# A change to a kernel

A Trainium2 kernel in raw Bass. Each change is traced through the code before it is run; then its result is given, and at the end why.

## The inputs

From the reference program:

~~~python
D_MODEL = 1024
BATCH = 1
SEQ = 256
DEPTH = 2
HEAD_DIM = 64
DIFF_W = (D_MODEL * 3 // 8)
DELTA_W = (D_MODEL * 3 // 8)
CONV_CH = D_MODEL - DIFF_W - DELTA_W
DIFF_HEADS = DIFF_W // HEAD_DIM
DIFF_DIM = HEAD_DIM // 2
DELTA_HEADS = DELTA_W // HEAD_DIM
CONV_WIDTH = 31
SHORT_CONV = 3
CHUNK = 64
Q_BLOCK = 128
D_FF = 4 * D_MODEL
IN_W = 2 * CONV_CH + 3 * DIFF_W + 4 * DELTA_W + 4 * DELTA_HEADS
NORM_EPS = 1e-6
GRID_W = 64
CTX_LEN = 256
N_MIXERS = 2
N_MLA_LAYERS = (DEPTH + N_MIXERS - 1) // N_MIXERS
N_POOL_LAYERS = DEPTH // N_MIXERS
MLA_HEADS = 8
QK_NOPE_DIM = 128
QK_ROPE_DIM = 64
V_HEAD_DIM = 128
Q_LORA_RANK = 384
KV_LORA_RANK = 256
MLA_IN_DIM = Q_LORA_RANK + KV_LORA_RANK + QK_ROPE_DIM
ROPE_THETA = 10000.0
POOL_WINDOWS = (2, 4, 8, 16)
N_POOL_GROUPS = 4
POOL_GROUP_DIM = D_MODEL // N_POOL_GROUPS
PEER_HEADS = 8
PEER_N_KEYS = 128
PEER_N_EXPERTS = PEER_N_KEYS * PEER_N_KEYS
PEER_QUERY_DIM = 256
PEER_HALF = PEER_QUERY_DIM // 2
PEER_TOPK = 16
def setup_inputs(seed=0):
    out = dict(first_inputs(seed))
    for name, value in second_inputs(seed + 1).items():
        if name != "x":
            out[name + "_2"] = value
    return out
def setup_inputs(seed=0):
    import zlib
    import numpy as np
    out = dict(_drawn_inputs(seed))
    spreads = {}
    factors = {'conv_ln_b': 4.242,
     'ctx_2': 8.0,
     'c_ctx_2': 6.676,
     'b_mod_2': 3.368,
     'mla_w_in_2': 2.962,
     'mla_q_norm_2': 8.0,
     'mla_kv_norm_2': 8.0,
     'mla_w_uq_2': 5.65,
     'mla_w_ukv_2': 2.893,
     'mla_w_o_2': 2.788,
     'pool_scale_2': 5.185}
    for name, (base, spread) in spreads.items():
        noise = np.random.default_rng([zlib.crc32(name.encode()), seed]).standard_normal(out[name].shape)
        drawn = base * np.exp(spread * noise) if base else spread * noise
        out[name] = jnp.asarray(drawn.astype(out[name].dtype))
    for name, factor in factors.items():
        out[name] = (out[name] * factor).astype(out[name].dtype)
    return out
~~~

## The kernel

This version passes the check below. Parts that the changes do not touch are left out, as marked.

~~~python
from contextlib import ExitStack
import math
import numpy as np
import concourse.bass as bass
from concourse import mybir
F32 = mybir.dt.float32
F32R = mybir.dt.float32r
U32 = mybir.dt.uint32
BF16 = mybir.dt.bfloat16
ALU = mybir.AluOpType
ACT = mybir.ActivationFunctionType
AX = mybir.AxisListType
P = 128
S = 256
TB = S // P
D = 1024
KT = D // P
DEPTH = 2
HD = 64
CONV_CH, CONV_W = 256, 31
PADC = CONV_W // 2
DH, NMAP, DD = 6, 12, 32
GH = 6
PAIRS = GH // 2
CHUNK = 64
MATS = 2 * GH * TB
GRP = 2 * TB
BLOCKS = GH * CHUNK
F_FF = 4096
RING = 4
SLOT = 2048
SPLIT = KT * S + 4 * D
BANK = 512
NBANK = 4
CTX = 256
MH, NOPE, ROPE, VD = 8, 128, 64, 128
QR, KVR = 384, 256
NK = 128
PH, TOPK = 8, 16
HH = 2 * PH
WINDOWS = (2, 4, 8, 16)
ALPHA = (2.0 * DEPTH) ** 0.25
NEG = -3.4e38
MIX_SLOTS, FF_SLOTS = 2 + 12 + 4, F_FF // P
Z_SLOTS, Z_BANK, BD = 12, 4, 24 + 384
LAYER_SLOTS = MIX_SLOTS + FF_SLOTS
# ... lines 47 to 53 stand in the diff
MOD_CHUNKS = 3
MOD_OPS = KT * (MOD_CHUNKS + 1)
MOD_COLS = 48 + 16
MOD_EARLY = 10
MOD_END = (KT * (MOD_CHUNKS + 1) + MOD_CHUNKS + 1, KT * (2 * MOD_CHUNKS + 1) + MOD_CHUNKS + 1)
class Stream:
    def __init__(self):
        self.base, self.before, self.prior = {}, {}, {}
        g, loads, last = 0, [0] * RING, [None] * RING
        order = []
        for _ in range(DEPTH):
            order += [("mix", MIX_SLOTS), ("ff", FF_SLOTS)]
        peer = lambda l: [(f"qk{l}", QK_SLOTS), (f"early{l}", HALF_SLOTS), (f"exp{l}", EXP_SLOTS), (f"late{l}", HALF_SLOTS)]
        order += [("mla", MLA_SLOTS)] + peer(0) + [("pool", POOL_SLOTS)] + peer(1)
        self.order = order
        seen = {}
        for seg, n in order:
            rep = seen.get(seg, 0)
            seen[seg] = rep + 1
            if rep == 0:
                self.base[seg], self.before[seg] = g, list(loads)
            if rep == 1:
                self.per_layer = [a - b for a, b in zip(loads, self.before[seg])] if seg == "mix" else self.per_layer
            for pos in range(n):
                r = self.ring(seg, pos)
                if pos < RING:
                    self.prior[(seg, rep, pos)] = last[r]
                last[r] = g
                loads[r] += 1
                g += 1
    def ring(self, seg, pos):
        return (pos + (seg[:5] == "early") + FF_RING * (seg == "ff")) % RING
    def loaded(self, seg, pos, lay=None):
# ... lines 87 to 89 left out
    def used(self, seg, pos, lay=None):
# ... lines 91 to 93 left out
class Jobs:
    def __init__(self, jobs):
        self.n = len(jobs)
        self.at, self.who, self.nth = {}, [], []
# ... lines 98 to 107 left out
        self.read = {w: ctx.enter_context(nc.semaphore(f"{name}_bank_read_{w}")) for w in ("act", "dve")}
# ... lines 109 to 112 left out
    def give(self, pe, key, it=None):
# ... lines 114 to 116 left out
        if i >= NBANK:
            w = self.who[i - NBANK]
            pe.wait_ge(self.read[w], self._at(it, self.total[w], self.nth[i - NBANK]))
        return i % NBANK
    def take(self, eng, who, key, it=None):
# ... lines 122 to 125 left out
        return i % NBANK
# ... lines 127 to 130 left out
    def peek(self, eng, key, it=None):
        i = self.at[key]
        eng.wait_ge(self.filled, self._at(it, self.n, i + 1))
        return i % NBANK
# ... lines 135 to 138 left out
def layer_jobs():
# ... lines 140 to 166 left out
    j += [(("h2", i), "dve") for i in range(4)]
# ... lines 168 to 172 left out
    def at(self, n=None, it=None):
# ... lines 174 to 190 left out
class Arena:
    def __init__(self, t, off=0):
        self.t, self.off = t, off
    def take(self, *dims):
        n = math.prod(dims)
        v = self.t[:, self.off:self.off + n]
        self.off += n
        assert self.off <= self.t.shape[1], (self.off, self.t.shape)
# ... lines 199 to 207 left out
LATE_COLS = 11 * P + 456
COLUMNS = (-0.5, 1e-6, 1e-5, 1.0 / D, 1.0 / HD)
C_COL = 3 * P
C_LATE = C_COL + len(COLUMNS)
# ... lines 212 to 214 left out
C_DIST = C_LATE + LATE_COLS
C_COS = C_DIST + TB * S
C_SIN = C_COS + S
C_POOL = C_SIN + S
CONST = C_POOL + len(WINDOWS) * S
def constants():
# ... lines 221 to 253 left out
    cols = np.tile(np.array([COLUMNS]), (P, 1))
    t = np.arange(S)
    cnt = [np.tile(1.0 / (np.clip(t + w // 2, 0, S) - np.clip(t - w // 2, 0, S))[None, :], (P, 1)) for w in WINDOWS]
    in_chunk = lambda m: np.concatenate([mats[m][0:CHUNK, 0:CHUNK], mats[m][CHUNK:P, CHUNK:P]], 0)
    out = [mats[m] for m in MATRICES[:3]] + [cols] + [mats[m] for m in MATRICES[3:]] + [in_chunk(m) for m in CHUNKED]
    col = np.arange(6 * P)[None, :]
    out += [np.concatenate([np.arange(12)[None, :] == 2 * t + i // HD for t in range(6)], 1), i == col // HD]
    out += [np.zeros((P, C_DIST - C_SPREAD - 6 * P))]
    out += [dist, np.tile(np.cos(ang).T, (4, 1)), np.tile(np.sin(ang).T, (4, 1))] + cnt
    return np.concatenate([np.asarray(a, np.float32) for a in out], 1)
def alibi(n):
    c = 2 ** int(math.floor(math.log2(n)))
    pow2 = lambda m: [(2.0 ** (-8.0 / m)) ** (i + 1) for i in range(m)]
    return pow2(n) if c == n else pow2(c) + pow2(2 * c)[0::2][:n - c]
V_PRE, V_MLP, V_TAP, V_CB, V_LNW, V_LNB, V_SUB, V_DN, V_DT = 0, 8, 16, 78, 80, 82, 84, 85, 86
VCOLS = V_DT + 27
R_LAM, R_ALOG, R_DTB, R_INIT = 0, 128, 140, 152
RCOLS = 153
DVE_STEPS, POOL_STEPS, ACT_STEPS = 181, 23, 10
class Ctx:
    pass
def plan_memory(nc, ctx, k):
    start = -(-nc.sbuf_base // 32) * 32
    ring = ctx.enter_context(nc.sbuf_tensor("ring", [P, RING * SLOT], F32))
    k.sb = ctx.enter_context(nc.sbuf_tensor("sb", [P, 53200 - RING * SLOT], F32))
    k.alias = lambda name, at, n: nc.alloc_sbuf_tensor_at(name, [P, n], F32R, offset=start + 4 * (RING * SLOT + at), align_bytes=4)
    k.psum = [ctx.enter_context(nc.psum_tensor(f"bank{i}", [P, BANK], F32)) for i in range(8)]
    a = Arena(k.sb)
    k.ring = [ring[:, i * SLOT:(i + 1) * SLOT] for i in range(RING)]
    ring_r = k.alias("ring_r", -RING * SLOT, RING * SLOT)
    k.ring_r = [ring_r[:, i * SLOT:(i + 1) * SLOT] for i in range(RING)]
    k.x = a.take(TB, D)
    k.hT_r = shaped(k.alias("hT_r", a.off, KT * S)[:, :], KT, S)
    k.hT = a.take(KT, S)
    k.stat = a.take(16)
    k.zero = a.take(64).bitcast(BF16)
    k.zero_row = a.take(256).bitcast(BF16)
    k.const = a.take(C_POOL)
    k.c = {m: k.const[:, i * P:(i + 1) * P] if i < 3 else k.const[:, C_LATE + (i - 3) * P:C_LATE + (i - 2) * P]
           for i, m in enumerate(MATRICES)}
    k.cc = {m: k.const[:, C_CHUNKED + i * CHUNK:C_CHUNKED + (i + 1) * CHUNK] for i, m in enumerate(CHUNKED)}
    k.head_sum = shaped(k.const[:, C_SUM:C_SPREAD], 6, 12)
    k.head_spread = k.const[0:12, C_SPREAD:C_SPREAD + 6 * P]
    k.dist = shaped(k.const[:, C_DIST:C_COS], TB, S)
    k.cos, k.sin = k.const[:, C_COS:C_SIN], k.const[:, C_SIN:C_POOL]
    k.minus_half, k.eps6, k.eps5, k.inv_d, k.inv_hd = (k.const[:, C_COL + i:C_COL + i + 1] for i in range(5))
    k.free = a.off
    k.late = k.free - (C_POOL - C_LATE)
    b = Arena(k.sb, k.free)
    b.take(8 * MATS * P)
    flat = [k.sb[:, k.free + i * MATS * P:k.free + (i + 1) * MATS * P] for i in range(8)]
    stack = lambda at: shaped(k.sb[:, k.free + at:k.free + at + MATS * CHUNK], MATS, CHUNK)
    k.D2 = stack(0)
    k.AT, _, k.DM, k.DT, k.EB, k.E, k.A, k.AQT = (stack(11008 + i * MATS * CHUNK) for i in range(8))
    k.LT, k.Y = k.DM, k.DT
    k.T, k.TT = k.EB, k.E
    k.prob = k.sb[:, k.free:k.free + NMAP * TB * S].rearrange("p (m q k) -> p m q k", m=NMAP, q=TB)
    k.ATd = [shaped(flat[2][:, i * 512:(i + 1) * 512], TB, S) for i in range(2)]
    k.qkd = shaped(flat[2][:, 1024:1024 + 1536], 6, S)
    at = lambda i, n: k.sb[:, k.free + i:k.free + i + n]
    k.od, k.dv, k.od2 = (shaped(at(8704 + i * 768, 768), TB, 384) for i in range(3))
    k.raw = shaped(at(11008, 9 * 258), 9, 258)
    k.sq = shaped(at(14080, 1536), 6, S)
    k.rn = at(20224, S)[0:12, :]
    k.post = [at(i * D, D) for i in range(2)]
    k.diag_r = shaped(at(18432, TB * P), TB, P)
    k.csig = shaped(at(23296, 512), 2, S)
    k.nwT = shaped(at(6144, 1536), 2, TB, PAIRS, P)
    k.junk = [at(20480 + i * 512, 512) for i in range(4)]
    k.tmp512 = [at(22528 + i * 512, 512) for i in range(4)]
    k.ff_at = k.free
    k.ff_hi = k.free + MATS * P
# ... lines 326 to 331 left out
    k.mix_h = [shaped(k.alias(f"mix_h{i}", b.off + i * KT * S, KT * S)[:, :], KT, S) for i in range(2)]
    k.kbg, k.kdec, k.vb = b.take(2, TB, 384), b.take(2, TB, 384), b.take(2, TB, 384)
    mix_w = [k.alias(f"mix_w{i}", k.free + i * SLOT, SLOT)[:, :] for i in range(4)]
    k.mix_high = {i: mix_w[n % 4] for n, i in enumerate(SPLIT_MIX)}
    k.st = b.take(2, PAIRS, P)
    scan = b.take(768)
    k.qse, k.v = at(3072, 384), at(3456, 384)
    k.cpad = shaped(scan[:, 0:2 * (S + 2 * PADC)], 2, S + 2 * PADC)
    k.cacc = b.take(2, S)
    k.csq = k.cacc
    k.ba = b.take(TB, 24)
    k.ga = b.take(TB, GH * 2)
    k.gb = b.take(TB, GH * 2)
    k.ge = b.take(TB, GH * 2)
    k.g = b.take(TB, GH * 2)
    k.beta = b.take(TB, GH * 2)
    k.gsum_c = b.take(TB, 24)
    k.eg = b.take(TB, GH * 2)
    k.ekd = b.take(TB, GH * 2)
    k.beg = b.take(TB, GH * 2)
    k.gl = b.take(4, 6)
    k.mx = b.take(NMAP, TB)
    k.ssum = b.take(NMAP, TB)
    k.rsum = b.take(NMAP, TB)
    k.negA = b.take(12)
    k.lam = b.take(8)
    k.lprod = b.take(2, 32)
    k.sub = b.take(1)
    k.onorm = b.take(12)
    k.mod_at = b.off - (MOD_CHUNKS + 1) * SLOT
    k.vec = b.take(VCOLS)
    k.row = b.take(RCOLS)
    k.cin = b.take(16 + 96)
# ... lines 365 to 370 stand in the diff
def group_cols(v, tb, dr, hp):
    return v[:, tb, dr * GH + hp:dr * GH + hp + 5:2]
class Release:
    def __init__(self, k):
        self.k, self.owed = k, 0
    def owe(self):
        self.owed += 1
    def pay(self, ins):
        if self.owed:
            ins.then_inc(self.k.weights_used, self.owed)
            self.owed = 0
def slot(k, pe, seg, pos, lay=None):
    r = STREAM.ring(seg, pos)
    pe.wait_ge(k.weights_loaded[r], STREAM.loaded(seg, pos, lay))
    return k.ring[r]
def pe_transpose_x(k, pe, J, key, lay, n, rel=None):
    banks = [J.give(pe, (key, i), lay) for i in range(4)]
    for tb in range(TB):
        pe.wait_ge(k.h_scaled.sem, k.h_scaled.at(n + tb + 1, lay))
        for i in range(4):
            for kk in range(2):
                t = pe.matmul(k.psum[banks[i]][:, kk * S + tb * P:kk * S + (tb + 1) * P],
                              k.x[:, tb, (2 * i + kk) * P:(2 * i + kk + 1) * P], k.diag_r[:, tb, :], start=True, stop=True)
                if rel is not None:
# ... lines 395 to 403 stand in the diff
        if rel is not None:
            rel.pay(m)
def mix_split(lay, i):
    return lay * MIX_SPLITS + SPLIT_MIX.index(i) + 2
def dve_mix_low(k, v, lay, i):
    r = STREAM.ring("mix", 2 + i)
    v.wait_ge(k.w_high_ready, mix_split(lay, i))
    v.tensor_tensor(k.ring_r[r], k.ring[r], k.mix_high[i].bitcast(F32), ALU.subtract).then_inc(k.w_low_ready, 1)
def act_mix_high(k, a, lay, i):
    r = STREAM.ring("mix", 2 + i)
    a.wait_ge(k.weights_loaded[r], STREAM.loaded("mix", 2 + i, lay))
    a.activation(k.mix_high[i], k.ring[r], ACT.Copy).then_inc(k.w_high_ready, 1)
def pe_layer(k, pe, lay):
    J, c, ps, rel = k.J1, k.c, k.psum, Release(k)
    wait = lambda sig, n=None: pe.wait_ge(sig.sem, sig.at(n, lay))
    pe_transpose_x(k, pe, J, "h", lay, 0)
    J.evac(pe, ("h", 2), lay)
    J.evac(pe, ("h", 3), lay)
    slots = []
    for tb in range(TB):
        b = J.give(pe, ("bd", tb), lay)
        for kt in range(KT):
            if len(slots) < 2 and kt % 4 == 0:
                slots.append(slot(k, pe, "mix", kt // 4, lay))
            m = pe.matmul(ps[b][:, 0:BD], k.hT[:, kt, tb * P:(tb + 1) * P], slots[kt // 4][:, (kt % 4) * BD:(kt % 4 + 1) * BD],
                          start=kt == 0, stop=kt == KT - 1)
            if tb == 1 and kt == 3:
                m.then_inc(k.weights_used, 1)
        m.then_inc(J.filled, 1)
    rel.owe()
    def project(i, key):
        if i in SPLIT_MIX:
# ... lines 436 to 440 left out
        for half in range(1 if key == ("s", 4) else 2):
            for kt in range(KT):
                to, cols = ps[b][:, half * S:(half + 1) * S], slice(half * 1024 + kt * P, half * 1024 + (kt + 1) * P)
                if i in SPLIT_MIX:
                    m = pe_three(pe, to, (k.mix_high[i][:, cols], k.ring_r[r][:, cols]), (k.mix_h[0][:, kt, :], k.mix_h[1][:, kt, :]),
                                 kt == 0, kt == KT - 1)
                else:
                    m = pe.matmul(to, w[:, cols], k.hT[:, kt, :], start=kt == 0, stop=kt == KT - 1)
# ... lines 449 to 463 left out
    for hp in range(2):
        for ch in range(4):
            tb, par = ch // 2, ch % 2
            cols = k.g[:, tb, :].rearrange("p (d a h) -> p d a h", d=2, h=2)[:, :, :, hp]
            m = pe.matmul(ps[b][hp * 64:hp * 64 + 64, ch * 6:ch * 6 + 6], c["same"][:, par * 64:par * 64 + 64], cols,
# ... lines 469 to 662 left out
                    m = pe.matmul(ps[b][rows, p * P:(p + 1) * P], k.sT[:, p, tb * P + par * 64:tb * P + par * 64 + 64],
                                  k.st[:, dr, p, :], start=True, stop=True)
            m.then_inc(J.filled, 1)
        J.evac(pe, ("v", n), lay)
        if n < 3:
            for dr, (tb, par) in enumerate(where):
                rows = slice(par * 64, par * 64 + 64)
                b = J.give(pe, ("kv", n, dr), lay)
                for p in range(PAIRS):
                    m = pe.matmul(ps[b][:, p * P:(p + 1) * P], k.kdec[rows, dr, tb, p * P:(p + 1) * P],
                                  k.v[rows, p * P:(p + 1) * P], start=True, stop=True)
                m.then_inc(J.filled, 1)
        b = J.give(pe, ("ao", n), lay)
        for dr, (tb, par) in enumerate(where):
            rows = slice(par * 64, par * 64 + 64)
            for h in range(GH):
                m = pe.matmul(ps[b][rows, h * HD:(h + 1) * HD], k.AQT[rows, GH * groups().index((dr, tb)) + h, :],
                              k.v[rows, h * HD:(h + 1) * HD], start=True, stop=True)
        m.then_inc(J.filled, 1)
        if n == 0:
            wait(k.z_read)
        if n < 3:
            out_kt(OUT_ORDER[n])
    wait(k.conv_out)
    out_kt(OUT_ORDER[3])
    out_kt(OUT_ORDER[4]).then_inc(k.weights_used, 2)
    wait(k.o_ready)
    pe_transpose_heads(k, pe, J, "yx", k.o, lay)
    J.evac(pe, ("yx", 1), lay)
    out_kt(OUT_ORDER[5]).then_inc(k.weights_used, 1)
    for tb in range(TB):
# ... lines 694 to 700 stand in the diff
        X = k.FF
        pe.wait_ge(X.u_split, X.base(lay) + 1)
        J.evac(pe, ("h2", [J.at[("h2", i)] % NBANK for i in range(4)].index(0)), lay)
        hi, lo = (lambda kt: X.uh[0][:, kt * P:(kt + 1) * P]), (lambda kt: X.ring_r[0][:, kt * P:(kt + 1) * P])
        for kt in range(KT):
            if kt % 2 == 0:
                wait(k.h_high, kt // 2 + 1)
            for w in (hi, lo):
                pe.matmul(ps[0][:, 0:S], w(kt), X.hh[:, kt, :], start=(kt, w) == (0, hi), stop=False)
        for kt in range(KT):
            if kt % 2 == 0:
                J.evac(pe, ("h2", kt // 2), lay)
            m = pe.matmul(ps[0][:, 0:S], hi(kt), k.hT_r[:, kt, :], start=False, stop=kt == KT - 1)
        m.then_inc(X.up, 1)
    pe_experts(k, pe, FF_SLOTS, k.FF, lay, k.y_ff, first_up, by_block=True)
    if lay == 0:
        pe_mod(k, pe, J, "mod", lay, 0, MOD_COLS)
        J.evac(pe, "mod", lay)
def pe_mod(k, pe, J, key, lay, c0, c1):
    pe.wait_ge(k.mod_added, MOD_END[lay])
    b = J.give(pe, key, lay if key == "mod" else None)
    for t in range(c0, c1):
        chunk, at = (1 + t // 16, t % 16) if t < 48 else (0, t - 48)
        m = pe.matmul(k.psum[b][:, t - c0:t - c0 + 64], k.mod_sum[:, chunk, at * P:(at + 1) * P], k.c["ones"][:, 0:64], start=True, stop=True)
    m.then_inc(J.filled, 1)
def pe_transpose_heads(k, pe, J, key, src, lay):
    for i in range(2):
        b = J.give(pe, (key, i), lay)
        for kk in range(2 if i == 0 else 1):
            for tb in range(TB):
                m = pe.transpose(k.psum[b][:, kk * S + tb * P:kk * S + (tb + 1) * P],
                                 src[:, tb, (2 * i + kk) * P:(2 * i + kk + 1) * P], k.c["ident"])
        m.then_inc(J.filled, 1)
def pe_experts(k, pe, n, X, lay, done, first, late=None, before_last=None, by_block=False):
    ps = k.psum
# ... lines 736 to 785 left out
def dve_evac_h(k, v, J, key, col, lay):
    for i in (1, 3):
        b = J.take(v, "dve", (key, i), lay)
        for kk in range(2):
            kt = 2 * i + kk
            m = v.tensor_scalar(k.hT[:, kt, :], k.psum[b][:, kk * S:(kk + 1) * S], k.vec[:, col + kt:col + kt + 1], None, ALU.mult)
        m.then_inc(J.read["dve"], 1)
def dve_post(k, v, st, lay, which, acc, done):
    v.wait_ge(k.post_loaded, lay * 32 + 32)
    half_of = lambda t, half: t[:, half * 512:(half + 1) * 512]
    def weighted(tb):
        v.wait_ge(acc.sem, acc.at(tb + 1, lay))
        second = (which, tb) == (0, 1)
        for half in (0, 1) if second else (1, 0):
            if half == 0 or second:
                v.wait_ge(k.y_squares.sem, k.y_squares.at(4 * which + 2 * tb + half + 1, lay))
            v.tensor_tensor(k.tmp512[2 * tb + half], k.psum[4 + 2 * tb + half][:, :], half_of(k.post[which], half), ALU.mult)\
             .then_inc(k.y_weighted.sem, 1)
    def added(tb):
# ... lines 805 to 809 left out
    if which == 0:
        for tb in range(TB):
            weighted(tb)
            added(tb)
    else:
        for step in (weighted, added):
# ... lines 816 to 828 left out
def dve_experts(k, v, seg, n, X, lay, factor, static=False, squared=False, aside=None):
# ... lines 830 to 902 left out
def dve_layer(k, v, sd, lay):
    J, c, ps = k.J1, k.c, k.psum
# ... lines 905 to 1033 left out
        for at, t, n in spans:
# ... lines 1035 to 1048 left out
    for name, to, E in (("kk", k.A, k.EB), ("qk", k.AQT, k.AQT)):
# ... lines 1050 to 1155 left out
    for i in range(4):
        wait(k.h_high, i + 1)
        b = J.take(v, "dve", ("h2", i), lay)
# ... lines 1159 to 1185 left out
def act_squares_x(k, a, lay, n, parts, done=None, at=None):
# ... lines 1187 to 1192 left out
def act_evac_h(k, a, J, key, col, lay):
    for i in (0, 2):
        b = J.take(a, "act", (key, i), lay)
        for kk in range(2):
            kt = 2 * i + kk
            m = a.activation(k.hT[:, kt, :], k.psum[b][:, kk * S:(kk + 1) * S], ACT.Copy, scale=k.vec[:, col + kt:col + kt + 1])
        m.then_inc(J.read["act"], 1)
def act_y_squares(k, a, lay, which, tb, acc):
    a.wait_ge(acc.sem, acc.at(tb + 1, lay))
    for half in range(2):
# ... lines 1203 to 1205 left out
        a.activation(k.junk[i], k.psum[4 + i][:, :], ACT.Square, scale=D ** -0.5,
                     accum_out=k.stat[:, 2 + i:3 + i]).then_inc(k.y_squares.sem, 1)
def act_evac_mod(k, a, J, key, lay, c0, c1):
    b = J.take(a, "act", key, lay if key == "mod" else None)
    a.activation(k.mod_raw[:, lay, c0:c1], k.psum[b][:, 0:c1 - c0], ACT.Copy).then_inc(J.read["act"], 1)
def act_layer(k, a, lay):
    J, ps = k.J1, k.psum
# ... lines 1213 to 1341 left out
    for i in range(4):
        b = J.peek(a, ("h2", i), lay)
# ... lines 1344 to 1363 left out
def act_experts(k, a, seg, n, X, lay, func, static=False, squared=False):
# ... lines 1365 to 1368 left out
    def tile(i, u, last=False):
        j = base + i * 4 + (u + 1)
        a.wait_ge(X.up, j)
        a.activation(X.r[u % 2], k.psum[u][:, 0:S], func).then_inc(X.acted, 1)
# ... lines 1373 to 1392 left out
    J, c = k.J1, k.c
# ... lines 1394 to 1435 left out
def sp_layers(k, sp):
# ... lines 1437 to 1439 left out
    def used(pos, lay, seg="mix"):
# ... lines 1441 to 1445 left out
    sp.dma_start(k.const[:, C_LATE:C_POOL], k.dram["const"][:, C_LATE:C_POOL]).then_inc(k.const_loaded, 16)
    for lay in range(DEPTH):
# ... lines 1448 to 1484 left out
SCORES, SCORE_BANK = 4, 4
# ... lines 1486 to 1529 left out
def plan_memory2(k):
# ... lines 1531 to 1533 left out
    b.take(SPLIT - (b.off - k.late))
# ... lines 1535 to 1539 left out
    k.exp_at = b.off
    hot = b.take(1024)
    k.hot.append(shaped(hot, 2, 4, P))
    work = b.off
# ... lines 1544 to 1546 left out
    k.zq_at = m.off
    k.zq, k.zkv, k.kr = m.take(3, S), m.take(2, TOK), m.take(TOK)
    k.zsq_at = m.off
# ... lines 1550 to 1552 left out
    k.kn_at = m.off
# ... lines 1554 to 1556 left out
    k.p_at = m.off
# ... lines 1558 to 1560 left out
    high = lambda name, at, n: k.alias(name, at, n)[:, :]
# ... lines 1562 to 1569 left out
    n = Arena(k.sb, m.off)
    assert n.off + 4 * D <= k.mod_at + SLOT
    k.gbc, k.lng, k.lnb, k.diag = n.take(D), n.take(D), n.take(D), n.take(8, P)
    k.ptmp = [k.diag.rearrange("p a b -> p (a b)")[:, i * 512:(i + 1) * 512] for i in range(2)]
    r = Arena(k.sb, work)
    k.qT = r.take(HH, S)
    k.s = r.take(TB, HH, NK)
    k.s2 = r.take(TB, 4, NK)
    k.val, k.ixf = r.take(TB, HH, TOPK), r.take(TB, HH, TOPK)
    k.ix = r.take(TB, HH, TOPK).bitcast(U32)
    k.cand, k.cand2 = (r.take(TB, 2, CANDS) for _ in range(2))
    k.decode = [r.take(TB, PH // 2, TOPK) for _ in range(3)]
    k.top, k.posa, k.posb = (r.take(TB, PH, TOPK) for _ in range(3))
    k.pos, k.pa_, k.pb_ = (r.take(TB, PH, TOPK).bitcast(U32) for _ in range(3))
    k.keys = r.take(SLOT)
    k.eq = r.take(TB, PH // 2, TOPK * TOPK)
    k.gsum = r.take(TB, PH // 2)
    k.sel = r.take(TB, 3, PH, TOPK)
    k.early = r.take(EARLY_SELECT, S)
    k.early2 = [k.sb[:, k.late + KT * S + i * S:k.late + KT * S + (i + 1) * S] for i in range(3)]
    k.early2.append(k.sb[:, k.exp_at + 3 * S:k.exp_at + 4 * S])
    high = lambda name, at, n: k.alias(name, at, n)[:, :]
    k.h_low = shaped(high("h_low", n.off, KT * S), KT, S)
    k.q_high = [high(f"q_high{i}", at, SLOT)
                for i, at in enumerate((k.late + KT * S, k.late + KT * S + SLOT, n.off + KT * S, n.off + KT * S + SLOT))]
    assert n.off + KT * S + 2 * SLOT <= k.block1_end - DEPTH * MOD_COLS
    q = Arena(k.sb, work)
    LZ = S + 24
    k.zp = q.take(KT, LZ)
    k.za = [q.take(2, LZ) for _ in range(2)]
    k.pooled = q.take(KT, S)
    k.LZ = LZ
    k.inv_count = q.take(len(WINDOWS), S)
def pe_transpose(k, pe, J, key, src, it=None, ready=None, at=None, warm=False):
    banks = [J.give(pe, (key, i), it) for i in range(4)]
    for tb in range(TB):
        if warm and tb:
            pe_warm(k, pe, SCORE_BANK, WARM_BLOCK[1])
        if ready is not None:
            pe.wait_ge(ready.sem, at(tb))
        for i in range(4):
            for kk in range(2):
                t = pe.transpose(k.psum[banks[i]][:, kk * S + tb * P:kk * S + (tb + 1) * P],
                                 src[:, tb, (2 * i + kk) * P:(2 * i + kk + 1) * P], k.c["ident"])
            if tb == TB - 1:
                t.then_inc(J.filled, 1)
def pe_row(k, pe, J, sig, it=None):
    pe.wait_ge(k.diag_ready.sem, sig)
    for i in range(2):
        b = J.give(pe, (("g", i)), it)
        pe.matmul(k.psum[b][:, :], k.c["ones"], k.diag[:, 4 * i:4 * i + 4, :], start=True, stop=True).then_inc(J.filled, 1)
def pe_out(k, pe, seg, pos0, src):
    for s in range(4):
        w = slot(k, pe, seg, pos0 + s)
        for tb in range(TB):
            for kk in range(2):
                kt = 2 * s + kk
                for half in range(2):
                    m = pe.matmul(k.psum[4 + 2 * tb + half][:, :], src[:, kt, tb * P:(tb + 1) * P],
                                  w[:, kk * D + half * 512:kk * D + (half + 1) * 512], start=kt == 0, stop=kt == KT - 1)
            if (s, tb) == (3, 0):
                m.then_inc(k.y2_acc.sem, 1)
        m.then_inc(k.weights_used, 1)
    pe.matmul(k.psum[0][:, 0:64], k.zero[:, :], k.zero_row[:, 0:64], start=True, stop=True).then_inc(k.y2_acc.sem, 1)
def pe_three(pe, out, left, right, start, stop):
    parts = ((left[0], right[0]), (left[0], right[1]), (left[1], right[0]))
    for i, (l, r) in enumerate(parts):
        m = pe.matmul(out, l, r, start=start and i == 0, stop=stop and i == 2)
    return m
def pe_out_three(k, pe, seg, pos0, src, w_high, done):
    for s in range(4):
        w = k.ring_r[STREAM.ring(seg, pos0 + s)]
        pe.wait_ge(k.w_low_ready, MLA_FIRST + done + s + 1)
        for tb in range(TB):
            for kk in range(2):
                kt = 2 * s + kk
                for half in range(2):
                    cols = slice(kk * D + half * 512, kk * D + (half + 1) * 512)
                    m = pe_three(pe, k.psum[4 + 2 * tb + half][:, :], [t[:, tb * P:(tb + 1) * P] for t in src(kt)],
                                 (w_high[pos0 + s][:, cols], w[:, cols]), kt == 0, kt == KT - 1)
# ... lines 1650 to 1652 left out
    pe.matmul(k.psum[0][:, 0:64], k.zero[:, :], k.zero_row[:, 0:64], start=True, stop=True).then_inc(k.y2_acc.sem, 1)
def pe_mla(k, pe):
    J, c, ps = k.J2, k.c, k.psum
# ... lines 1656 to 1714 left out
    for h in range(MH):
        b = J.give(pe, ("uk", h))
        for kt in range(2):
            cols = slice(h * 256 + kt * P, h * 256 + (kt + 1) * P)
            m = pe_three(pe, ps[b][:, :], (hi[:, cols], lo[:, cols]), (k.kv_high[:, kt, :], k.kv_low[:, kt, :]), kt == 0, kt == 1)
# ... lines 1720 to 1723 left out
    for i in range(8):
        tok, half = slice(i // 2 * P, (i // 2 + 1) * P), i % 2
        b = J.give(pe, ("uv", i))
        for kt in range(2):
            cols = slice(kt * D + half * 512, kt * D + (half + 1) * 512)
            m = pe_three(pe, ps[b][:, :], (k.kv_high[:, kt, tok], k.kv_low[:, kt, tok]), (hi[:, cols], lo[:, cols]), kt == 0, kt == 1)
# ... lines 1730 to 1735 left out
    def score_pair(n):
        for i in (n, n + 1):
# ... lines 1738 to 1740 left out
            m = pe.matmul(ps[SCORE_BANK + i % SCORES][:, :], k.qn[:, h, qb * P:(qb + 1) * P], k.kn[:, h, :], start=True, stop=False)
            rel.pay(m)
        for i in (n, n + 1):
            h, qb = unit(i)
            rows = slice((h % 2) * ROPE, (h % 2 + 1) * ROPE)
            pe.matmul(ps[SCORE_BANK + i % SCORES][:, :], k.qr[rows, h // 2, qb * P:(qb + 1) * P], k.kr[rows, :], start=False, stop=True)\
              .then_inc(k.s_filled, 1)
    def attend(h):
        J.evac(pe, ("pt", 4 * (h // 2) + 2 + h % 2))
        b = J.give(pe, ("o", h))
        for kb in range(4):
            m = pe.matmul(ps[b][:, 0:S], k.vv[:, kb, h * VD:(h + 1) * VD], k.pT[h % 2][:, kb, :], start=kb == 0, stop=kb == 3)
        m.then_inc(J.filled, 1)
    for n in range(0, SCORES, 2):
        score_pair(n)
    J.evac(pe, ("uv", 6))
    J.evac(pe, ("uv", 7))
    for n in range(2 * MH):
        pe.wait_ge(k.p_ready, n + 1)
        b = J.give(pe, ("pt", n))
        for kb in range(4):
            m = pe.transpose(ps[b][:, kb * P:(kb + 1) * P], k.p[n % SCORES][:, kb * P:(kb + 1) * P], c["ident"])
        m.then_inc(J.filled, 1)
        if n % 2 and n + SCORES < 2 * MH:
            score_pair(n + SCORES - 1)
        if n % 4 == 3 or n % 4 == 0 and n:
            attend(n // 2 - 1)
    attend(MH - 1)
    J.evac(pe, ("o", MH - 1))
    pe_row(k, pe, J, 1)
    J.evac(pe, ("g", 1))
    pe_out_three(k, pe, "mla", 8, lambda kt: (k.o_high[kt], k.hT_r[:, kt, :]), k.mla_high, 3)
    pe_mod(k, pe, J, "mod2", 1, MOD_EARLY, 48)
    J.evac(pe, "mod2")
def pe_peer(k, pe, l):
    J, c, ps = k.J3, k.c, k.psum
    if l:
        pe_warm(k, pe, (k.J4.at[("g", 1)] + 1) % NBANK, WARM_BLOCK[0])
    pe_transpose(k, pe, J, "xt", k.x, l, k.x2_done, lambda tb: k.x2_done.at(4 * l + tb + 1), warm=l == 1)
    J.evac(pe, ("xt", 2), l)
    J.evac(pe, ("xt", 3), l)
    rel = Release(k)
    def query(h):
        r = STREAM.ring(f"qk{l}", h)
        if h in SPLIT_QUERIES:
            pe.wait_ge(k.w_low_ready, query_split(l, h) + l + 1)
        else:
            pe.wait_ge(k.weights_loaded[r], STREAM.loaded(f"qk{l}", h))
        b = J.give(pe, ("q", h), l)
        for kk in range(2):
            for kt in range(KT):
                to, w = ps[b][:, kk * S:(kk + 1) * S], slice(kk * D + kt * P, kk * D + (kt + 1) * P)
                if h in SPLIT_QUERIES:
                    m = pe_three(pe, to, (k.q_high[query_high(h)][:, w], k.ring_r[r][:, w]), (k.PX.hh[:, kt, :], k.h_low[:, kt, :]),
                                 kt == 0, kt == KT - 1)
                else:
                    m = pe.matmul(to, k.ring[r][:, w], k.hT[:, kt, :], start=kt == 0, stop=kt == KT - 1)
                rel.pay(m) if kt == 0 else None
        m.then_inc(J.filled, 1)
        rel.owe()
    def score(h):
        J.evac(pe, ("q", h), l)
        b = J.give(pe, ("s", h), l)
        for tb in range(TB):
            for a in range(2):
                hh = 2 * h + a
                m = pe.matmul(ps[b][:, (2 * tb + a) * P:(2 * tb + a + 1) * P], k.qT[:, hh, tb * P:(tb + 1) * P],
                              k.keys[:, hh * P:(hh + 1) * P], start=True, stop=True)
                rel.pay(m)
        m.then_inc(J.filled, 1)
    def early_up(t):
        w = slot(k, pe, f"early{l}", t // 2)
# ... lines 1813 to 1842 left out
    for g in range(W_GROUPS):
        if g == J.at[("eu", EARLY_SELECT - 1)] % NBANK:
# ... lines 1845 to 1852 left out
        t, b = EARLY_SELECT + e, 4 + e % 4
        if part == 0:
            w = slot(k, pe, f"early{l}", t // 2)
            if e >= 4:
                pe.wait_ge(k.up_read, l * EARLY_BUILD + e - 3)
        for kt in (2 * part, 2 * part + 1):
            m = pe.matmul(ps[b][:, 0:S], w[:, (t % 2) * D + kt * P:(t % 2) * D + (kt + 1) * P], k.hT[:, kt, :],
                          start=kt == 0, stop=kt == KT - 1)
            rel.pay(m) if kt == 0 else None
        if part == 3:
            m.then_inc(k.up_filled, 1)
            if t % 2:
                rel.owe()
    def first_up():
        X = k.PX
        pe.wait_ge(k.w_read, base + W_GROUPS - 3)
        pe.wait_ge(X.u_split, X.base(l) + 1)
        pe.wait_ge(k.hh_ready, l + 1)
        hi, lo = (lambda kt: X.uh[0][:, kt * P:(kt + 1) * P]), (lambda kt: X.ring_r[0][:, kt * P:(kt + 1) * P])
        for kt in range(KT):
            for w in (hi, lo):
                m = pe.matmul(ps[0][:, 0:S], w(kt), X.hh[:, kt, :], start=(kt, w) == (0, hi), stop=False)
                rel.pay(m)
        for kt in range(KT):
            if kt % (KT // 2) == 0:
                pe.wait_ge(X.h_split, 2 * l + 1 + kt // (KT // 2))
            m = pe.matmul(ps[0][:, 0:S], hi(kt), k.hT_r[:, kt, :], start=False, stop=kt == KT - 1)
        m.then_inc(X.up, 1)
        pe.wait_ge(k.up_read, (l + 1) * EARLY_BUILD)
        pe.wait_ge(k.w_read, base + W_GROUPS)
        pe_clear(k, pe)
    pe_experts(k, pe, EXP_SLOTS, k.PX, l, k.y_exp, first_up, l, lambda: pe_row(k, pe, J, 2 * l + 2, l))
def pe_pool(k, pe):
    J, ps = k.J4, k.psum
    pe_warm(k, pe, (k.J3.at[("g", 1)] + 1) % NBANK, WARM_BLOCK[0])
    pe_transpose(k, pe, J, "xt", k.x, None, k.x2_done, lambda tb: k.x2_done.at(2 + tb + 1), warm=True)
    J.evac(pe, ("xt", 2))
    J.evac(pe, ("xt", 3))
    rel = Release(k)
    for i in range(4):
        w = slot(k, pe, "pool", i)
        b = J.give(pe, ("z", i))
        for kk in range(2):
            for kt in range(KT):
                m = pe.matmul(ps[b][:, kk * S:(kk + 1) * S], w[:, kk * D + kt * P:kk * D + (kt + 1) * P], k.hT[:, kt, :],
                              start=kt == 0, stop=kt == KT - 1)
                rel.pay(m) if kt == 0 else None
        m.then_inc(J.filled, 1)
        rel.owe()
    w = slot(k, pe, "pool", 4)
    for g in range(4):
        pe.wait_ge(k.pooled_ready, g + 1)
        b = J.give(pe, ("gp", g))
        for dt in range(2):
            for kt in range(2):
                o = (g * 4 + dt * 2 + kt) * P
                m = pe.matmul(ps[b][:, dt * S:(dt + 1) * S], w[:, o:o + P], k.pooled[:, 2 * g + kt, :], start=kt == 0, stop=kt == 1)
                rel.pay(m)
        m.then_inc(J.filled, 1)
    rel.owe()
    pe.wait_ge(k.diag_ready.sem, 3)
    J.evac(pe, ("gp", 2))
    J.evac(pe, ("gp", 3))
    for i in range(2):
        b = J.give(pe, ("g", i))
        m = pe.matmul(ps[b][:, 0:64], k.zero[:, :], k.zero_row[:, 0:64], start=True, stop=True)
        rel.pay(m)
        pe.matmul(ps[b][:, :], k.c["ones"], k.diag[:, 4 * i:4 * i + 4, :], start=True, stop=True).then_inc(J.filled, 1)
    J.evac(pe, ("g", 1))
    pe_out(k, pe, "pool", 5, k.hT)
def mod_evac(k, eng, J, who, key, dst, shift, scale, it=None):
    for i in range(4):
# ... lines 1925 to 1927 left out
        for kk in range(2):
            kt = 2 * i + kk
            src = k.psum[b][:, kk * S:(kk + 1) * S]
# ... lines 1931 to 1938 left out
def dve_post_norm(k, v, sd, J, n, acc, at, it=None):
# ... lines 1940 to 1944 left out
    for tb in range(TB):
        v.wait_ge(acc.sem, acc.at(at + tb + 1))
        for half in range(2):
            t = k.ptmp[half]
            xs = k.x[:, tb, half * 512:(half + 1) * 512]
            sd.link(v.tensor_tensor(t, k.psum[4 + 2 * tb + half][:, :], k.gbc[:, half * 512:(half + 1) * 512], ALU.mult))
# ... lines 1951 to 1969 left out
def dve_affine_scale(k, v, sd, J, n, it=None):
# ... lines 1971 to 1979 left out
def dve_h_columns(k, v, sd, ns, done):
    cols = ((0, SC2, SH2), (1, SC1, SH1), (1, SC2, SH2))
    for n in ns:
        l, scale, shift = cols[n]
# ... lines 1984 to 2004 left out
def dve_mla(k, v, sd):
    J, ps = k.J2, k.psum
# ... lines 2007 to 2044 left out
    def maximum(n):
        v.wait_ge(k.s_filled, n + 1)
        sd.link(v.tensor_reduce(k.amx[:, n:n + 1], ps[SCORE_BANK + n % SCORES][:, :], AX.X, ALU.max))
# ... lines 2048 to 2085 left out
def act_query_high(k, a, l, i):
    r = STREAM.ring(f"qk{l}", i)
    a.wait_ge(k.weights_loaded[r], STREAM.loaded(f"qk{l}", i))
    if i - 4 in SPLIT_QUERIES:
        k.J3.peek(a, ("q", i - 4), l)
# ... lines 2091 to 2112 left out
        for at, rows, n in ((0, slice(0, FULL_ROWS), TOPK), (FULL, slice(FULL_ROWS, TOPK), PART_COLS)):
# ... lines 2114 to 2155 left out
def dve_peer(k, v, sd, l):
    J = k.J3
# ... lines 2158 to 2215 left out
def dve_pool(k, v, sd):
    J = k.J4
# ... lines 2218 to 2238 left out
    for g in (1, 3):
        b = J.take(v, "dve", ("gp", g))
        for dt in range(2):
            m = v.tensor_scalar(k.hT[:, 2 * g + dt, :], k.psum[b][:, dt * S:(dt + 1) * S],
# ... lines 2243 to 2245 left out
def act_gate_row(k, a, J, n, it=None):
    for i in range(2):
        a.dma_start((k.lng, k.lnb)[i], k.dram["ln"][n:n + 1, i * D:(i + 1) * D].to_broadcast([P, D])).then_inc(k.ln_loaded, 16)
    for i in range(2):
        b = J.take(a, "act", ("g", i), it)
        a.activation(k.gbc[:, i * 512:(i + 1) * 512], k.psum[b][:, :], ACT.Copy).then_inc(J.read["act"], 1)
def act_keys(k, a, l):
    a.dma_start(k.keys, k.dram["w2"][KEY_SLOTS[l]]).then_inc(k.keys_loaded, 16)
def act_mla(k, a, sa):
    J, ps = k.J2, k.psum
# ... lines 2256 to 2286 left out
    def soft(n):
# ... lines 2288 to 2290 left out
        a.activation(k.p[n % SCORES], ps[SCORE_BANK + n % SCORES][:, :], ACT.Exp, bias=k.amx[:, n:n + 1], scale=SCALE,
# ... lines 2292 to 2308 left out
def act_peer(k, a, sa, l):
    J = k.J3
# ... lines 2311 to 2313 left out
    def query(h):
        b = J.take(a, "act", ("q", h), l)
        a.activation(k.qT[:, 2 * h:2 * h + 2, :], shaped(k.psum[b][:, :], 2, S), ACT.Copy).then_inc(J.read["act"], 1)
    def score(h):
        b = J.take(a, "act", ("s", h), l)
        a.activation(k.s[:, :, 2 * h:2 * h + 2, :], shaped(k.psum[b][:, :], TB, 2, NK), ACT.Copy).then_inc(J.read["act"], 1)
# ... lines 2320 to 2323 left out
    def early_up(t):
        b = J.take(a, "act", ("eu", t), l)
        a.activation(k.early[:, t, :], k.psum[b][:, 0:S], ACT.Gelu).then_inc(J.read["act"], 1)
# ... lines 2327 to 2348 left out
    for i, (arr, n) in enumerate(((0, 2), (2, 1))):
        b = J.take(a, "act", ("rt", i), l)
        a.activation(k.rT[:, arr:arr + n, :], shaped(k.psum[b][:, 0:n * S], n, S), ACT.Copy).then_inc(J.read["act"], 1)
# ... lines 2352 to 2354 left out
    for g in range(W_GROUPS):
# ... lines 2356 to 2358 left out
        a.activation(k.W[:, 4 * g:4 * g + 4, :], shaped(k.psum[g % 4][:, :], 4, P), ACT.Copy).then_inc(k.w_read, 1)
        e = g // 4
        if g % 4 == 3:
# ... lines 2362 to 2365 left out
            a.activation(k.early2[i], k.psum[4 + e % 4][:, 0:S], ACT.Gelu).then_inc(k.up_read, 1)
# ... lines 2367 to 2379 left out
def act_pool(k, a, sa):
    J = k.J4
# ... lines 2382 to 2384 left out
    a.dma_start(k.inv_count[:, :, :], k.dram["const"][:, C_POOL:CONST].rearrange("p (w s) -> p w s", s=S)).then_inc(k.counts_loaded, 16)
    mod_evac(k, a, J, "act", "xt", lambda kt: k.hT[:, kt, :], k.hshift[:, 1, :], k.hscale[:, 1, :])
    a.wait_ge(k.zp_cleared, 2)
    for i in range(4):
        b = J.take(a, "act", ("z", i))
        a.activation(k.zp[:, 2 * i:2 * i + 2, 8:8 + S], shaped(k.psum[b][:, :], 2, S), ACT.Copy).then_inc(J.read["act"], 1)
    for g in (0, 2):
        b = J.take(a, "act", ("gp", g))
        for dt in range(2):
            m = a.activation(k.hT[:, 2 * g + dt, :], k.psum[b][:, dt * S:(dt + 1) * S], ACT.Copy,
# ... lines 2395 to 2405 left out
def sp_second(k, sp, upto=9):
# ... lines 2407 to 2414 left out
    def peer(l, off):
        early, normal = HALF_SLOTS, HALF_SLOTS + EXP_SLOTS
        experts = k.dram["experts"][l]
        return [(f"qk{l}", QK_SLOTS, k.dram["w2"][off:off + QK_SLOTS]), (f"early{l}", HALF_SLOTS, experts[0:early]),
# ... lines 2419 to 2439 left out
class Pass:
    def __init__(self, k, ctx, nc, name, n, at, hi, shift=0):
# ... lines 2442 to 2446 left out
        hidden = k.alias(f"{name}_hidden", at, 4 * S)
        self.gh, self.gl = ([hidden[:, (2 * j + i) * S:(2 * j + i + 1) * S] for i in range(2)] for j in range(2))
        high = k.alias(f"{name}_high", hi, SPLIT)
# ... lines 2450 to 2458 left out
def build(nc, dram, out, upto=9):
    with ExitStack() as ctx:
# ... lines 2461 to 2560 left out
        k.const_loaded = sem("const_loaded")
        k.zeroed = sem("zeroed")
        k.stored = sem("stored")
        k.counts_loaded = sem("counts_loaded")
        k.mod_added = sem("mod_added")
        k.mod_loaded = [sem(f"mod_loaded{c}") for c in range(MOD_CHUNKS)]
        k.ctx_loaded = sem("ctx_loaded")
        k.c_loaded = sem("c_loaded")
        k.sums_zeroed = sig("sums_zeroed", 1)
        k.weights_loaded = [sem(f"weights_loaded{r}") for r in range(RING)]
        k.J1 = Jobs(layer_jobs()).sems(ctx, nc, "layer")
        k.J2 = Jobs(mla_jobs()).sems(ctx, nc, "mla")
        k.J3 = Jobs(peer_jobs()).sems(ctx, nc, "peer")
        k.J4 = Jobs(pool_jobs()).sems(ctx, nc, "pool")
        k.PX = Pass(k, ctx, nc, "peer_pass", EXP_SLOTS, k.exp_at, k.late)
        k.FF = Pass(k, ctx, nc, "ff", FF_SLOTS, k.ff_at, k.ff_hi, FF_RING)
        block = ctx.enter_context(nc.Block())
        @block.sync
        def _(sp):
            sp.dma_start(k.x[:, :, :], dram["x"].rearrange("(t p) d -> p t d", p=P)).then_inc(k.start_loaded, 16)
            sp.dma_start(k.const[:, 0:C_LATE], dram["const"][:, 0:C_LATE]).then_inc(k.start_loaded, 16)
            sp_layers(k, sp)
            if upto > 1:
                sp_second(k, sp, upto)
            if upto == 1:
                sp.wait_ge(k.x_done.sem, k.x_done.at(None, 1))
            else:
                sp.wait_ge(k.x2_done.sem, 7 if upto > 4 else 2 * (upto - 1))
            for tb in range(TB):
                if upto > 4 and tb:
                    sp.wait_ge(k.x2_done.sem, 8)
                sp.dma_start(out[tb * P:(tb + 1) * P, :], k.x[:, tb, :]).then_inc(k.stored, 16)
# ... lines 2593 to 2599 stand in the diff
                pe_layer(k, pe, lay)
            if upto > 1:
                pe_mla(k, pe)
            if upto > 2:
                pe_peer(k, pe, 0)
            if upto > 3:
                pe_pool(k, pe)
            if upto > 4:
                pe_peer(k, pe, 1)
        @block.vector
# ... lines 2610 to 2615 stand in the diff
            for lay in range(DEPTH):
                dve_layer(k, v, sd, lay)
            if upto > 1:
                dve_mla(k, v, sd)
            if upto > 2:
                dve_peer(k, v, sd, 0)
            if upto > 3:
                dve_pool(k, v, sd)
            if upto > 4:
                dve_peer(k, v, sd, 1)
        @block.scalar
        def _(a):
            a.dma_start(k.cin[:, :], dram["c_in"]).then_inc(k.c_loaded, 16)
            for lay in range(DEPTH):
                act_layer(k, a, lay)
            if upto > 1:
                act_mla(k, a, None)
            if upto > 2:
                act_peer(k, a, None, 0)
            if upto > 3:
                act_pool(k, a, None)
            if upto > 4:
                act_peer(k, a, None, 1)
        @block.gpsimd
        def _(p):
            p.wait_ge(k.start_loaded, 32)
            for lay in range(DEPTH):
                pool_layer(k, p, lay)
            st2 = Steps(p, k.pool2_step, 0)
            for n in range(min(upto, 5) - 1):
                pool_ln_rstd(k, p, st2, n)
# ... lines 2647 to 2680 left out
def cols(v):
    return v.reshape(-1, P).T
def lay_out(i):
# ... lines 2684 to 2687 left out
    for l in range(DEPTH):
# ... lines 2689 to 2692 left out
        vec.append(np.concatenate([cols(i["pre_mix_w"][l]), cols(i["pre_mlp_w"][l]), tap, cols(i["conv_dw_b"][l]),
                                   cols(i["conv_ln_w"][l]), cols(i["conv_ln_b"][l]), two(i["diff_subln_w"][l]),
# ... lines 2695 to 2723 left out
    c_in = np.concatenate([cols(i["c_2"][0]), cols(i["c_ctx_2"])] + [cols(i["b_mod_2"][l]) for l in range(DEPTH)], 1)
    first3 = lambda a: [cols(a.reshape(2 * DEPTH, D)[n]) for n in range(3)]
    vec2 = np.concatenate([cols(i["mla_q_norm_2"][0]), cols(i["mla_kv_norm_2"][0]),
                          cols(i["pool_scale_2"][0])] + first3(i["ln_g_2"]) + first3(i["ln_b_2"]), 1)
# ... lines 2728 to 2743 left out
~~~

## The check

Each version is built for the chip and then run in the instruction-level simulator with its race detector on. The run must end, and the outputs must be finite and agree with the reference within bounds. A version can fail by a data race, a semaphore race, a deadlock, NaN or inf, wrong values, a read of memory that it has not written, or a refusal by the build. The simulator fills memory that was never written with NaN and refuses most reads of bytes that still belong to an earlier tile. The race detector takes semaphore waits and drains, with what follows from them, as order. Queue order serves between TensorE's matmuls and transposes, except in the row-tile case below; on another engine it does not order a compute instruction's write after an earlier compute instruction's read, whatever the distance. It also counts as data races, when nothing orders them, two engines on one PSUM bank and 32-partition quadrant, reads included; two matmuls from different row tiles of one tiling mode into one bank and quadrant; and two Pool instructions in which different Q7 cores both read or both write the same 16 partitions, the cores being counted from each operand's start partition. A wait on an engine's compute instruction covers its earlier compute instructions. Most reads of SBUF or PSUM bytes last written under another tensor's name are refused, padding included.

## Change 1, to the kernel above

~~~diff
--- before.py
+++ after.py
@@ -47,7 +47,7 @@
 FF_RING = MIX_SLOTS % RING
 MLA_SLOTS, QK_SLOTS, EXPERTS, POOL_SLOTS = 12, 8, 128, 9
 EARLY_SELECT, EARLY_BUILD = 20, 16
-WARM_BEGIN, WARM_MIX, WARM_BLOCK = 24, 21, (26, 11)
+WARM_BEGIN, WARM_BLOCK = 24, (26, 11)
 EARLY = EARLY_SELECT + EARLY_BUILD
 EXP_SLOTS, HALF_SLOTS = EXPERTS - EARLY, EARLY // 2
 SELECT_GROUPS, BUILD_GROUPS = EARLY_SELECT // 4, EARLY_BUILD // 4
@@ -365,6 +365,7 @@
     k.cs = b.take(16)
     k.mod_raw = b.take(DEPTH, MOD_COLS)
     k.block1_end = b.off
+    k.zeros_r = k.alias("zeros_r", k.block1_end, 456)
     k.mod_in = [k.sb[:, k.ff_hi + SPLIT + i * SLOT:k.ff_hi + SPLIT + (i + 1) * SLOT] for i in range(MOD_CHUNKS)]
     k.mod_sum = shaped(k.sb[:, k.mod_at:k.mod_at + (MOD_CHUNKS + 1) * SLOT], MOD_CHUNKS + 1, SLOT)
     k.ctx = shaped(k.sb[:, k.mod_at - TB * D:k.mod_at], TB, D)
@@ -395,9 +396,15 @@
                     rel.pay(t)
             if tb == TB - 1:
                 t.then_inc(J.filled, 1)
-def pe_warm(k, pe, bank, n):
+def pe_warm(k, pe, bank, n, forms=()):
     for _ in range(n):
         pe.matmul(k.psum[bank][:, :], k.zero[:, :], k.zero_row[:, :], start=True, stop=True)
+    for times, weights, moving, cols, added in forms:
+        for i in range(times):
+            pe.matmul(k.psum[bank][:, 0:cols], k.zeros_r[:, weights:weights + P], k.zeros_r[:, moving:moving + cols],
+                      start=i == 0 or not added, stop=i == times - 1 or not added)
+MIX_FORMS = (((8, 8, 136, 320, False), (8, 8, 135, 320, False), (8, 8, 136, 320, True), (8, 8, 135, 320, True)),
+             ((8, 8, 136, 256, False), (8, 8, 137, 256, False), (8, 9, 140, 256, True), (8, 9, 141, 256, True), (8, 8, 134, 320, True)))
 def pe_clear(k, pe, rel=None):
     for b in range(4):
         m = pe.matmul(k.psum[4 + b][:, :], k.zero[:, :], k.zero_row[:, :], start=True, stop=False, skip_group_check=True)
@@ -694,7 +701,7 @@
         out_kt(OUT_ORDER[6], (tb,))
         out_kt(OUT_ORDER[7], (tb,)).then_inc(k.y_acc.sem, 1)
     rel.owe()
-    pe_warm(k, pe, J.at[("h2", 0)] % NBANK, WARM_MIX)
+    pe_warm(k, pe, J.at[("h2", 0)] % NBANK, 0, MIX_FORMS[lay])
     pe_transpose_x(k, pe, J, "h2", lay, 2, rel)
     pe_clear(k, pe)
     def first_up():
@@ -2593,7 +2600,7 @@
             sp.wait_ge(k.stored, 32)
         @block.tensor
         def _(pe):
-            pe.wait_ge(k.zeroed, 2)
+            pe.wait_ge(k.zeroed, 3)
             pe_warm(k, pe, 0, WARM_BEGIN)
             pe.wait_ge(k.start_loaded, 32)
             for lay in range(DEPTH):
@@ -2610,6 +2617,7 @@
         def _(v):
             v.memset(k.zero[:, :], 0.0).then_inc(k.zeroed, 1)
             v.memset(k.zero_row[:, :], 0.0).then_inc(k.zeroed, 1)
+            v.memset(k.zeros_r[:, :].bitcast(F32), 0.0).then_inc(k.zeroed, 1)
             v.memset(k.mod_raw[:, :, :], 0.0).then_inc(k.mod_added, MOD_CHUNKS + 1)
             v.wait_ge(k.start_loaded, 32)
             sd = Steps(v, k.dve2_step, 0)
~~~

### Trace

1. The diff, hunk by hunk.
 - Constants: `WARM_MIX` goes; `WARM_BEGIN, WARM_BLOCK = 24, (26, 11)` stay.
 - `plan_memory`: new `k.zeros_r`, an F32R alias of 456 columns at `k.block1_end`.
 - `pe_warm`: new argument `forms`; F32R matmuls from `zeros_r` into columns `0:cols` of one bank. New table `MIX_FORMS`, one entry per layer.
 - `pe_layer`: the warm call before the "h2" transposes takes 0 bf16 matmuls and `MIX_FORMS[lay]`.
 - Tensor block: the wait on `k.zeroed` rises from 2 to 3.
 - Vector block: a third memset, on `zeros_r` viewed as F32, increments `zeroed`.

2. Constants. The removed name had one printed use, the call in `pe_layer`, which the diff also changes. The other printed warm calls use `WARM_BEGIN`, `WARM_BLOCK[0]` and `WARM_BLOCK[1]`, with four positional arguments at most, so `forms=()` leaves their loop empty.

3. Does the alias fit? Before the big arena: x 2048, hT 2048, stat 16, zero 64, zero_row 256. C_POOL: C_LATE = 384 + 5 = 389; LATE_COLS = 1408 + 456 = 1864; C_DIST = 2253; C_COS = 2765; C_SIN = 3021; C_POOL = 3277. So `k.free` = 7709. `b.take(8 * MATS * P)` with MATS 24 adds 24576, giving 32285. Then kbg, kdec, vb 4608 (36893); st 768; scan 768; cacc 512 (38941). ba 48, five of 24, gsum_c 48, three of 24, gl 24, mx/ssum/rsum 72 bring 39325. negA to onorm add 97, giving 39422. vec 113, row 153, cin 112, cs 16 and mod_raw 128 give 39944 on the printed takes; `block1_end` is that plus anything that the omitted lines 326 to 331 take. On the printed takes alone the alias ends at 40400 columns, against 53200 - 8192 = 45008 in `sb`. On the printed takes the gap is 4608 columns, 18432 bytes, and the takes of the omitted lines must fit in it.

4. Which printed buffer of the first phase reaches past `block1_end`? `mod_in` starts at `ff_hi + SPLIT` = 10781 + 6144 = 16925 and ends at 23069. `mod_sum` ends where `vec` begins, 522 columns below `block1_end`. `mix_h` starts at an arena offset before kbg and spans 4096. The `at(...)` views end near 7709 + 24576. None reaches past `block1_end`. `mod_raw` is the last take and ends exactly where the alias begins, so its memset does not overlap.

5. Do later-phase buffers reuse those bytes while the warm reads are pending? The arenas of `plan_memory2` may run over them: `r` from `work` holds many thousands of columns, and the lines fixing `work` are omitted. PE reads `zeros_r` only in the two `pe_layer` calls. The writers of `act_mla`, `dve_mla` and the later parts are queued after their own layer 1. There ACT and DVE consume "h2" banks filled by PE after the warm matmuls (`t.then_inc(J.filled, 1)`), and a wait on a PE instruction covers its earlier ones. Later writes therefore follow the last warm read. Whether an omitted line places some persistent vector at `block1_end` and loads it early is not shown.

6. Who writes the bytes, and under which name? `v.memset(k.zeros_r[:, :].bitcast(F32), 0.0)` writes through the tensor `zeros_r`, all 128 partitions and 456 columns. The PE reads use the same tensor, so the name rule is met. No read of these bytes under `sb` in the first phase is printed. The bitcast on such a view is also used in `k.mix_high[i].bitcast(F32)`.

7. Semaphore `zeroed`. Three DVE memsets give 1 + 1 + 1 = 3, and PE has `pe.wait_ge(k.zeroed, 3)`. Only 3 of 3 satisfies it, so each of the three writes has completed. The memsets stand before `v.wait_ge(k.start_loaded, 32)` and need nothing from PE, hence no cycle. Mod_raw's memset increments `mod_added`, unaffected by the insertion. The wait precedes both layers, covering all `zeros_r` reads.

8. Operand bounds. Tuple order is times, weights, moving, cols, added. Layer 0, first form: weights 8:136, moving 136:456, columns 0:320. Second: moving 135:455. Layer 1: moving 136:392, 137:393; then weights 9:137 with 140:396 and 141:397; last, weights 8:136 with 134:454. The maximum is 456, exactly the allocation. Each address is a multiple of 4 bytes; the Trainium skill asks alignment to the element size, so 135 and 9 are legal. Outputs of 320 or 256 fp32 fit one 512-column bank.

9. Does the F32R pairing hold? Both operands are F32R, SBUF, K = 128 and M = 128, as in `pe_three`. Could the builder refuse F32R bytes produced through an F32 memset? `dve_mix_low` writes through the F32R view; the new memset does not. The Trainium skill does not say that such a producer is illegal, and zero has the same bits in either form. This stays a small residual.

10. Accumulation flags. With `added` False every matmul has start and stop True. With `added` True, i = 0 starts, i = 1 to 6 have neither, and i = 7 stops: a closed group of eight over identical columns. The next form again starts. All products are 0 x 0 = 0. Afterwards `pe_transpose_x` uses start and stop True on each 128-column output, clearing bits and overwriting; no stale column is added to.

11. Bank conflict. The bank is `J.at[("h2", 0)] % NBANK`, the same as before, at the same queue position and before `J.give` inside `pe_transpose_x`. The old call wrote 512 columns of all quadrants there 21 times; the new one writes 320 or fewer columns of the same quadrants. Conflict is counted per bank and quadrant, so the footprint is identical. The preceding waits, such as `J.evac(pe, ("yx", 1), lay)`, are untouched. New issue time alters no ordering edge. All matmuls span the full row tile, so no row-tile pairing arises.

12. Release counts: `rel.owe()` precedes the warm and is paid in `pe_transpose_x`. The warm pays nothing in either version.

13. Weighing. The riskiest new access is the PE read of `zeros_r`, closed by `pe.wait_ge(k.zeroed, 3)` against the third memset. Residual risks are an omitted user of the columns past `block1_end` and a builder rule on F32R producers. No printed line leads to a fault; a pass is forecast.

Verdict before the run: it passes the check (chance of passing: 77 in 100).

### Result

The version passed the check. It also gave the right result on a Trainium2 chip.

## Why change 1 passed

A near version read memory that it had not written, or went out of bounds:

~~~text
RuntimeError: Attempt to read data for sbuf tensor const_r_51 (id: 10) accessed memory that's potentially conflicting with
  - sb (line 278, 
~~~

From that version to this one (the hunks that bear on the fault; 2 others are left out):

~~~diff
--- before.py
+++ after.py
@@ -289,5 +289,4 @@
     k.zero = a.take(64).bitcast(BF16)
     k.zero_row = a.take(256).bitcast(BF16)
-    k.const_r = k.alias("const_r", a.off, C_POOL)
     k.const = a.take(C_POOL)
     k.c = {m: k.const[:, i * P:(i + 1) * P] if i < 3 else k.const[:, C_LATE + (i - 3) * P:C_LATE + (i - 2) * P]
@@ -367,4 +366,5 @@
     k.mod_raw = b.take(DEPTH, MOD_COLS)
     k.block1_end = b.off
+    k.zeros_r = k.alias("zeros_r", k.block1_end, 456)
     k.mod_in = [k.sb[:, k.ff_hi + SPLIT + i * SLOT:k.ff_hi + SPLIT + (i + 1) * SLOT] for i in range(MOD_CHUNKS)]
     k.mod_sum = shaped(k.sb[:, k.mod_at:k.mod_at + (MOD_CHUNKS + 1) * SLOT], MOD_CHUNKS + 1, SLOT)
@@ -402,11 +402,8 @@
     for times, weights, moving, cols, added in forms:
         for i in range(times):
-            pe.matmul(k.psum[bank][:, 0:cols], k.const_r[:, weights:weights + P], k.const_r[:, moving:moving + cols],
+            pe.matmul(k.psum[bank][:, 0:cols], k.zeros_r[:, weights:weights + P], k.zeros_r[:, moving:moving + cols],
                       start=i == 0 or not added, stop=i == times - 1 or not added)
-DIST = -(-C_DIST // 16) * 16
-MIX_FORMS = (((6, 0, DIST, 512, False), (6, 0, DIST + 1, 512, False), (6, 0, DIST, 512, True)),
-             ((6, 1, DIST, 512, False), (6, 1, DIST + 1, 512, True), (6, 0, DIST + 2, 512, True)))
-BLOCK_FORMS = (((10, 0, 128, 256, False), (10, 0, 129, 256, False), (10, 1, 129, 256, True), (10, 0, 128, 256, True)),
-               ((10, 0, 130, 256, True), (10, 1, 128, 256, True), (10, 128, 0, 256, True), (10, 0, 64, 256, True)))
+MIX_FORMS = (((8, 8, 136, 320, False), (8, 8, 135, 320, False), (8, 8, 136, 320, True), (8, 8, 135, 320, True)),
+             ((8, 8, 136, 256, False), (8, 8, 137, 256, False), (8, 9, 140, 256, True), (8, 9, 141, 256, True), (8, 8, 134, 320, True)))
 def pe_clear(k, pe, rel=None):
     for b in range(4):
@@ -1786,5 +1783,5 @@
     J, c, ps = k.J3, k.c, k.psum
     if l:
-        pe_warm(k, pe, (k.J4.at[("g", 1)] + 1) % NBANK, 0, BLOCK_FORMS[1])
+        pe_warm(k, pe, (k.J4.at[("g", 1)] + 1) % NBANK, WARM_BLOCK[0])
     pe_transpose(k, pe, J, "xt", k.x, l, k.x2_done, lambda tb: k.x2_done.at(4 * l + tb + 1), warm=l == 1)
     J.evac(pe, ("xt", 2), l)
@@ -1895,5 +1892,5 @@
 def pe_pool(k, pe):
     J, ps = k.J4, k.psum
-    pe_warm(k, pe, (k.J3.at[("g", 1)] + 1) % NBANK, 0, BLOCK_FORMS[0])
+    pe_warm(k, pe, (k.J3.at[("g", 1)] + 1) % NBANK, WARM_BLOCK[0])
     pe_transpose(k, pe, J, "xt", k.x, None, k.x2_done, lambda tb: k.x2_done.at(2 + tb + 1), warm=True)
     J.evac(pe, ("xt", 2))
@@ -2604,5 +2601,5 @@
         @block.tensor
         def _(pe):
-            pe.wait_ge(k.zeroed, 2)
+            pe.wait_ge(k.zeroed, 3)
             pe_warm(k, pe, 0, WARM_BEGIN)
             pe.wait_ge(k.start_loaded, 32)
@@ -2621,4 +2618,5 @@
             v.memset(k.zero[:, :], 0.0).then_inc(k.zeroed, 1)
             v.memset(k.zero_row[:, :], 0.0).then_inc(k.zeroed, 1)
+            v.memset(k.zeros_r[:, :].bitcast(F32), 0.0).then_inc(k.zeroed, 1)
             v.memset(k.mod_raw[:, :, :], 0.0).then_inc(k.mod_added, MOD_CHUNKS + 1)
             v.wait_ge(k.start_loaded, 32)
~~~

The most fragile point is the name under which the warm-up operands are written. `k.zeros_r` is an F32R alias over bytes that also lie inside `sb`, and PE reads it under that name. The line that keeps this right is `v.memset(k.zeros_r[:, :].bitcast(F32), 0.0).then_inc(k.zeroed, 1)`: it writes all 456 columns under the same name. PE's `pe.wait_ge(k.zeroed, 3)` needs all three increments, so it orders that write before both layers' warm matmuls. The largest column read is 136 + 320 = 456, exactly the allocation.

In the near version the operands were `k.const_r`, an alias of the constant area. The printed writers of those bytes in the first phase are loads into `k.const[:, 0:C_LATE]` and `k.const[:, C_LATE:C_POOL]`, views of `sb`; no printed line writes `const_r`. The message names `const_r_51` against `sb`, which ties the refusal to that alias. The refused read is likely the first `MIX_FORMS` matmul of layer 0, the first printed read of `const_r`; the message does not name the instruction.

The deciding rule comes from the statement of the check: most reads of bytes last written under another tensor's name are refused. Whether the near version would run on a chip is not shown; this version gave the right result on one.

The trace in hindsight. Step 6 decided it, asking who writes the bytes and under which name; step 7 ordered that write before the reads. On the printed takes alone the arena sum recounts to 39944 and the alias end to 40400 of 45008 columns; the largest operand column recounts to 456. Steps 3 and 5 rest partly on left-out lines (326 to 331, and those fixing `work`), and step 5 argues only for ACT and DVE writers, not for Sync or Pool. The pass settles for this run the doubt in step 9 about an F32 memset feeding F32R matmuls, and the doubt about another user of the columns past `block1_end`.

To carry over. When a change makes an engine read an aliased tensor, find a write made under that same alias name, covering every column read, and what orders it before the first read; for most reads a load into the overlapped tensor's name does not satisfy this check.
